# A change to a kernel

A Trainium2 kernel in raw Bass. Each change is traced through the code before it is run; then its result is given, and at the end why.

## The inputs

From the reference program:

~~~python
D_MODEL = 1024
BATCH = 1
SEQ = 512
DEPTH = 1
MLSTM_HEADS = 4
MLSTM_HEAD_DIM = D_MODEL // MLSTM_HEADS
MLSTM_WIDTH = MLSTM_HEADS * MLSTM_HEAD_DIM
MLSTM_CONV = 4
MLSTM_CHUNK = 128
ATTN_GROUPS = ((128, 1), (512, 4), (2048, 16))
ATTN_HEADS_PER_GROUP = 8
ATTN_HEAD_DIM = 64
ATTN_N_GROUPS = len(ATTN_GROUPS)
ATTN_HEADS = ATTN_N_GROUPS * ATTN_HEADS_PER_GROUP
ATTN_WIDTH = ATTN_HEADS * ATTN_HEAD_DIM
ATTN_OUT = ATTN_HEADS_PER_GROUP * ATTN_HEAD_DIM
ATTN_BLOCK = 128
N_BUCKETS = 32
MAX_DISTANCE = 2048
D_FF = -(-8 * D_MODEL // (3 * 256)) * 256
EPS = 1e-6
IN_SIZES = (MLSTM_WIDTH, MLSTM_WIDTH, MLSTM_WIDTH, 2 * MLSTM_HEADS, MLSTM_WIDTH,
            ATTN_WIDTH, ATTN_WIDTH, ATTN_WIDTH, 2 * D_MODEL)
IN_WIDTH = sum(IN_SIZES)
GLA_HEADS = 4
GLA_DK = 128
GLA_DV = 256
GLA_GATE_RANK = 16
GLA_TAU = 16.0
GLA_CHUNK = 64
NSA_HEADS = 8
NSA_GROUPS = 2
NSA_REP = NSA_HEADS // NSA_GROUPS
NSA_DH = 64
NSA_CMP_LEN = 32
NSA_CMP_STRIDE = 16
NSA_SLC_LEN = 64
def setup_inputs(seed=0):
    out = dict(first_inputs(seed))
    for name, value in second_inputs(seed + 1).items():
        if name != "x":
            out[name + "_2"] = value
    return out
def setup_inputs(seed=0):
    import zlib
    import numpy as np
    out = dict(_drawn_inputs(seed))
    spreads = {}
    factors = {'conv_b': 5.586, 'mlstm_norm_g': 4.632, 'nsa_cmp_pe_k_2': 29.98, 'norm_ffn_g': 3.435}
    for name, (base, spread) in spreads.items():
        noise = np.random.default_rng([zlib.crc32(name.encode()), seed]).standard_normal(out[name].shape)
        drawn = base * np.exp(spread * noise) if base else spread * noise
        out[name] = jnp.asarray(drawn.astype(out[name].dtype))
    for name, factor in factors.items():
        out[name] = (out[name] * factor).astype(out[name].dtype)
    return out
~~~

## The kernel

This version passes the check below. Parts that the changes do not touch are left out, as marked.

~~~python
import numpy as np
import concourse.bass as bass
from concourse import mybir
from contextlib import ExitStack
D = 1024
S = 512
DFF = 2816
NR = 3
NW = 3
FFN_PARTS = [(0, 8), (8, 16), (16, 22)]
EPS = 1e-6
NEG = -1e30
# ... lines 13 to 21 left out
_at = 0
for _name, _n in [("ident", 128), ("big", 128), ("mean", 128), ("sel", 512), ("ba", 512), ("bc", 124),
                  ("m01", 124), ("glam", 128), ("unfold", 128), ("strip", 4),
                  ("residue", 4)]:
# ... lines 26 to 31 stand in the diff
        u.append((name, j, k0, k))
    def ffn(sfx):
        for a, b in FFN_PARTS:
            for t in range(a, b):
                add("gate" + sfx, t)
# ... lines 37 to 61 left out
        add("gb", j)
    for j in range(8):
        add("pb", j, 0, 4)
    for j in range(8):
# ... lines 66 to 84 stand in the diff
    for j in range(8):
        add("mn", j)
    for j in range(8):
        add("pn", j, 0, 4)
# ... lines 89 to 99 left out
SB = [2, 3, 4]
OB = 7
NSA_PARTS = [(0, (0, 1)), (3, (0,)), (3, (1,)), (2, (0,)), (2, (1,)), (1, (0, 1))]
def unit_of(name, j=0, k0=0):
    return AT[(name, j, k0)]
class Signal:
    def __init__(self, sem, reached, by=1):
        self.sem, self.reached, self.by, self.n = sem, reached, by, 0
    def next(self, *name):
        self.n += self.by
        self.named(*name)
        return self.sem, self.by
    def named(self, *name):
        assert self.reached.setdefault(name, (self.sem, self.n)) == (self.sem, self.n), name
# ... lines 114 to 116 left out
    def wait_ge(self, sem, value):
        if sem is not None and self.passed.get(id(sem), 0) < value:
            self.passed[id(sem)] = value
            self.eng.wait_ge(sem, value)
# ... lines 121 to 123 left out
class Order:
    def __init__(self):
        self.ring, self.taken, self.turn = [0, 1, 2, 3], 0, 0
        self.holder, self.bank, self.before, self.later = {}, {}, {}, []
        self.turns_apart = False
    def hold(self, bank, *key):
        self.bank[key], self.before[key] = bank, self.holder.get(bank)
        self.holder[bank] = key
# ... lines 132 to 134 left out
    def turn_bank(self, *key):
        self.hold(5 + self.turn % 2, *key)
        self.turn += 1
    def none(self, *a):
        pass
    start = load = split = products = evict = after = fold = spread = none
    ones = gates_1 = gates_2 = bias_vector = store_vectors = gate_columns = none
# ... lines 142 to 149 stand in the diff
class Fill:
    def __init__(self, e, work, points):
        self.e, self.work, self.points = e, list(work), points
        self.total, self.q, self.acc, self.done = 4 * sum(isinstance(x, int) for x in self.work), 0, 0, 0
    def step(self):
        e = self.e
        while self.work:
            it = self.work[0]
            if isinstance(it, int):
                if self.q < 4:
                    quarter(e, it, self.q)
                    if self.q == 3:
# ... lines 162 to 178 stand in the diff
        for _ in range(n):
            self.step()
            self.done += 1
    def __call__(self, w=1):
        self.acc += w * self.total / self.points
        while self.done < int(self.acc + 1e-6):
            self.step()
            self.done += 1
    def drain(self, last=False):
        while self.work:
            self.step()
        if last:
            flush_all(self.e)
def flush(e, turns=True):
    for _ in range(len(e.later)):
        what, i, part = e.later.pop(0)
        if what == "unit":
            name = UNITS[i][0]
            if name in TOKENS and part == 1:
                if not turns:
                    e.later.append((what, i, part))
                    continue
                e.turn_bank("tokens", i)
            e.after(i, part)
            if part < PARTS[name]:
                e.later.append(("unit", i, part + 1))
        elif what == "decay":
            e.decay(i, part)
            if part < 2:
                e.later.append(("decay", i, part + 1))
        elif what == "log_sigmoids":
            e.log_sigmoids_end()
            e.decay(0, 0)
            e.later.append(("decay", 0, 1))
        elif what == "final":
            e.final_norm(i)
            if i < 7:
                e.later.append(("final", i + 1, 1))
def flush_all(e):
    while e.later:
        flush(e)
# ... lines 220 to 235 left out
def unit(e, i):
    nk = UNITS[i][3]
    ahead(e, i)
    e.sum_bank("sum", i)
    if nk == 6:
        e.products(i, range(6))
    else:
        e.products(i, range(nk // 2))
        flush(e)
        e.products(i, range(nk // 2, nk))
    flush(e)
    evict(e, i)
def lead(e, a, norm, last=True):
# ... lines 249 to 288 left out
def mlstm(e):
# ... lines 290 to 304 left out
    e.ring = [0, 1]
    at = 7
    for h in range(4):
        n = 8 if h < 3 else 11
        fill = Fill(e, range(at, at + n), 15)
# ... lines 310 to 329 left out
        fill.drain(h == 3)
# ... lines 331 to 334 left out
def attention_blocks(e):
    items = [(hp, b) for hp in range(4) for b in range(4)]
    at, e.turns_apart = unit_of("qa", 1), True
    for m, (hp, b) in enumerate(items):
        if b == 0:
            n = 9 if hp < 3 else 8
            fill = Fill(e, range(at, at + n), 4 if hp < 3 else 7)
            at += n
        if hp and b == 0:
            fill.quarters(2)
            e.hold(OB, "pv", hp - 1, 3)
            e.attention_out(hp - 1, 3)
        fill(0.5)
        if hp and b == 0:
            e.choose_strips(hp - 1)
# ... lines 350 to 355 stand in the diff
        if hp and b == 0:
            e.hold(4, "unfolded", hp - 1)
            e.unfold(hp - 1)
        if hp and b == 1:
            merge(e, hp - 1)
        if b:
            e.hold(OB, "pv", hp, b - 1)
            e.attention_out(hp, b - 1)
# ... lines 364 to 370 stand in the diff
    e.hold(4, "unfolded", 3)
    e.unfold(3)
    e.hold(OB, "pv", 3, 3)
    e.attention_out(3, 3)
    fill()
    merge(e, 3)
    fill.drain(True)
# ... lines 378 to 384 left out
    e.ring = [0, 1, 2, 3]
# ... lines 386 to 391 left out
    e.ring = [0, 1]
# ... lines 393 to 395 left out
    e.ring = [0, 1, 2, 3]
# ... lines 397 to 401 left out
def ffn(e, sfx, norm):
    e.enter_ffn(sfx)
    at = unit_of("gate" + sfx)
    for a, b in FFN_PARTS:
# ... lines 406 to 409 left out
        for i in range(at, at + n + 8):
            unit(e, i)
        at += n + 8
def gla(e):
    e.enter_gla()
    at = unit_of("small2")
    lead(e, at, "n3")
    for h in range(4):
# ... lines 418 to 467 stand in the diff
    items = [(i, *x) for i in range(4) for x in [(), *NSA_PARTS]]
    fill = Fill(e, range(at, at + 24), len(items) + 1.5)
    def ask(it):
        for hd in (0, 1):
            e.hold(SB[hd], "nqk", it, hd)
# ... lines 473 to 490 left out
    for m, it in enumerate(items):
# ... lines 492 to 509 left out
    fill.drain(True)
    e.split_yn(3)
    e.ring = [0, 1, 2, 3]
# ... lines 513 to 540 left out
def build(nc, xT_d, wst_d, con_d, col_d, relb_d, oh_d, wa2_d, w1_d, w2_d, out_d, scr_d):
# ... lines 542 to 547 left out
    with ExitStack() as ctx:
# ... lines 549 to 561 left out
        PS = ctx.enter_context(nc.psum_tensor("PS", [128, 8, 512], f32))
# ... lines 563 to 568 left out
        def signal(name, by=1):
# ... lines 570 to 572 left out
        def at(*name):
            return reached[name] if counted else reached.get(name, (None, 0))
# ... lines 575 to 581 left out
        pe_done = {n: signal("pe_" + n) for n in ("norm", "mlstm", "attn", "gla", "nsa")}
        act_done = {n: signal("act_" + n) for n in ("norm", "mlstm", "attn", "ffn", "gla", "nsa")}
        dve_done = {n: signal("dve_" + n) for n in ("norm", "mlstm", "attn", "ffn", "gla", "nsa")}
        pool_done = {n: signal("pool_" + n) for n in ("norm", "mlstm", "ffn", "gla")}
# ... lines 586 to 589 left out
        wa2_in, w1_in, w2_in = signal("wa2_in", 16), signal("w1_in", 16), signal("w2_in", 16)
        out_done = [signal(f"out_done{i}", 16) for i in range(2)]
        V = A = T = G = S = Mute()
        def f(ap):
            return ap.bitcast(f32)
        def col(name, j=0, p0=0, p1=128, n=1):
            return COL[p0:p1, COLS[name] + j:COLS[name] + j + n]
# ... lines 597 to 600 left out
        def ident(n=128):
            return con("ident", 0, n, 0, n)
        def part(a, n):
            assert a + n <= 20224
            return AR[:, a:a + n]
        def parts(a, *sizes):
            out = []
            for n in sizes:
                out.append(part(a, n))
                a += n
            return out
        def heads_of(ap, t=4):
            return ap.rearrange("p (t e) -> p t e", t=t)
# ... lines 614 to 633 left out
        ST = [stats[:, 48 * i:48 * i + 48].rearrange("p (x k b i) -> p x k b i", x=3, k=2, b=4) for i in range(2)]
# ... lines 635 to 637 left out
        gb3 = SLOT[0][:, 0:4096].rearrange("p (j t) -> p j t", j=8)
        sgt = SS[0][:, 0:512]
        EB0, EB1, ENB0, ENB1, EKD0, EKD1, NQ0, NQ1, NQ2, NQ3, NKC, NVC, NKS, NKW, NVS, NVW = parts(0, *[512] * 16)
        EB, ENB, EKD, NQ = [EB0, EB1], [ENB0, ENB1], [EKD0, EKD1], [NQ0, NQ1, NQ2, NQ3]
# ... lines 642 to 651 stand in the diff
        kcT, vcs = part(2080, 32), part(2112, 128)
        ZZ, EE = [EB[0]] + NQ[0:3], [ENB[0], NKS, NKW, NVS]
        glam = con("glam").bitcast(i32)
        glam4 = bass.AP(glam.tensor, glam.offset, [list(glam.ap[0]), [0, 4], [1, 128]])
        NPC, Sc, nst = parts(0, 1024, 248, 64)
# ... lines 657 to 721 left out
        class Sync(Order):
            def start(s):
# ... lines 724 to 728 left out
                S.dma_start(C[:, :], con_d).then_inc(*con_in.next("con"))
                S.dma_start(tab[0:32, :], relb_d).then_inc(*table_in.next("tab"))
                S.dma_start(oh[0:33, :], oh_d).then_inc(*table_in.next("oh"))
                s.load(3)
                s.load(4)
            def load(s, i):
                name, j, k0, nk = UNITS[i]
                if i >= NR:
                    sp.wait_ge(*at("lo", i - NR))
                d = S.dma_start(RAW[:, i % NR, 0:nk * 128], wst_d[i, :, 0:nk * 128])
                d.then_inc(*raw_in[i % NR].next("raw", i))
            def store_vectors(s):
                sp.wait_ge(*at("free", "vector", 2))
                d = S.dma_start(scr_d.rearrange("g h i -> h g i"), vecs[0:24, :].rearrange("p (g i) -> p g i", g=3))
                d.then_inc(*vector_out.next("vectors"))
            def enter_attention(s):
                sp.wait_ge(*at("vectors"))
                sp.wait_ge(*at("summed", 3, 3))
            def load_bias(s, hp):
                if hp > 1:
                    sp.wait_ge(*at("free", "qk", hp - 2, 3, 0))
                for i in (0, 1):
                    for g, a, n in ((2, 0, 128), (1, 128, 128), (0, 256, 256)):
                        src = bass.AP(scr_d.tensor, scr_d.offset + (g * 32 + 2 * hp + i) * 384, [[1, 128], [1, n]])
                        d = S.dma_start(BI[hp % 2][:, 512 * i + a:512 * i + a + n], src)
                        d.then_inc(*bias_in[hp % 2].next("bias", hp, i, g))
            def attention_softmax(s, hp, b):
                if b == 3 and hp < 2:
                    s.load_bias(hp + 2)
            def enter_gla(s):
# ... lines 759 to 769 stand in the diff
                    S.dma_start(out_d[:, j, :], XT[:, j, :]).then_inc(*out_done[0].next("out", j))
            def finish(s):
                sp.wait_ge(*at("out", 6))
                sp.wait_ge(*at("out", 7))
        class Tensor(Order):
            def free(s, *key):
                if s.before[key]:
                    pe.wait_ge(*at("free", *s.before[key]))
            def products(s, i, ks):
# ... lines 779 to 781 left out
                for k in ks:
# ... lines 783 to 790 left out
                    if k == nk - 1:
                        m.then_inc(*unit_sum.next("unit", i))
            def fold(s, norm):
# ... lines 794 to 802 left out
                t.then_inc(*pe_done["norm"].next("folded", norm))
# ... lines 804 to 918 left out
            def attention_out(s, hp, b):
# ... lines 920 to 924 left out
                blocks = [(0, 0, b - 1, b > 0, False), (0, 128, b, b == 0, True), (1, 256, b, True, False),
# ... lines 926 to 931 left out
                t.then_inc(*pe_done["attn"].next("pv", hp, b))
            def unfold(s, hp):
# ... lines 934 to 936 left out
                t.then_inc(*pe_done["attn"].next("unfolded", hp))
            def shares(s, hp):
                pe.wait_ge(*at("share", hp))
                for x in (0, 1):
# ... lines 941 to 947 left out
                    t.then_inc(*pe_done["attn"].next("shared", hp, x))
            def log_sigmoids(s):
                pe.wait_ge(*at("wa2"))
                pe.wait_ge(*at("alpha"))
                for h in range(4):
# ... lines 953 to 955 left out
                    t.then_inc(*pe_done["gla"].next("ls_sum", h))
            def gla_scores(s, h):
                b = s.bank["attn", h]
                s.free("attn", h)
                pe.wait_ge(*at("free", "sum", unit_of("gq", h)))
                pe.wait_ge(*at("free", "sum", unit_of("gk", h)))
                for t_ in range(4):
                    o = t_ * 128
# ... lines 964 to 1003 stand in the diff
                for m in range(16):
                    for c in (0, 1):
                        if m == 0:
                            pe.wait_ge(*at("w1", c))
                            pe.wait_ge(*at("blocks", c))
                        t = T.matmul(PS[64 * c:64 * c + 64, b, 0:62], W1[c][:, 64 * m:64 * m + 64],
                                     BLK[c][:, 62 * m:62 * m + 62], start=m == 0, stop=m == 15)
                t.then_inc(*pe_done["gla"].next("hidden"))
            def compress_out(s):
                b = s.bank["compressed",]
                s.free("compressed")
                pe.wait_ge(*at("w2"))
                pe.wait_ge(*at("free", "compress"))
                for g in (0, 1):
                    T.matmul(PS[64 * g:64 * g + 64, b, 0:31], w2s[0:64, 0:64], hid[0:64, 31 * g:31 * g + 31], start=True,
                             stop=True)
                for g in (0, 1):
                    t = T.matmul(PS[0:31, b, 128 + 64 * g:192 + 64 * g], hid[64:128, 31 * g:31 * g + 31],
                                 w2s[64:128, 192:256], start=True, stop=True)
                t.then_inc(*pe_done["gla"].next("compressed"))
            def nsa_scores(s, it):
                i, n, branches = it
                W = 128 * (n + 1)
                pe.wait_ge(*at("free", "sum", unit_of("kw")))
# ... lines 1028 to 1034 left out
                t.then_inc(*pe_done["nsa"].next("scored", it))
            def few_scores(s, it):
                pe.wait_ge(*at("free", "sum", unit_of("kw")))
                pe.wait_ge(*at("free", "compressed"))
# ... lines 1039 to 1045 left out
                t.then_inc(*pe_done["nsa"].next("scored", it))
            def nsa_turn(s, it, hd):
# ... lines 1048 to 1053 left out
                t.then_inc(*pe_done["nsa"].next("p_turned", it, hd))
# ... lines 1055 to 1084 left out
        class Scalar(Order):
# ... lines 1086 to 1203 left out
            def split_ya(s, h):
                for j in (0, 1):
                    act.wait_ge(*at("free", "hm", h, j))
                    t = A.activation(AH[:, 2 * h + j, :], ya[j], ACT.Copy, scale=1.0)
                    t.then_inc(*act_done["mlstm"].next("ya", "hi", 2 * h + j))
            def attention_softmax(s, hp, b):
                act.wait_ge(*at("max", hp, b))
                for i in (0, 1):
                    for x, a in ((0, score_column(b)), (2, 256)):
                        P = SS[b % 2][:, 512 * i + a:512 * i + (512 if x else 256)]
                        t = A.activation(P, P, ACT.Exp, bias=ST[hp % 2][:, x, 0, b, i:i + 1],
                                         accum_out=ST[hp % 2][:, x, 1, b, i:i + 1])
                t.then_inc(*act_done["attn"].next("p", hp, b))
            def attention_turn(s, hp, b, i):
                if i:
# ... lines 1219 to 1221 left out
                    t.then_inc(*act_done["attn"].next("free", "turn", hp, b, i))
            def attention_out(s, hp, b):
# ... lines 1224 to 1226 left out
                t.then_inc(*act_done["attn"].next("free", "pv", hp, b))
            def unfold(s, hp):
                act.wait_ge(*at("below", hp))
                A.activation(e_x, e_x, ACT.Exp).then_inc(*act_done["attn"].next("weight", hp))
            def split_yb(s, hp):
                act.wait_ge(*at("yb", hp))
                t = A.activation(AH[:, hp, :], yb, ACT.Copy, scale=1.0)
                t.then_inc(*act_done["attn"].next("yb", "hi", hp))
            def log_sigmoids(s):
                for h in range(4):
                    act.wait_ge(*at("ls_abs", h))
                    A.activation(EE[h], EE[h], ACT.Exp, scale=-1.0).then_inc(*act_done["gla"].next("ls_exp", h))
                for h in range(4):
                    act.wait_ge(*at("ls_exp", h))
                    t = A.activation(EE[h], EE[h], ACT.Ln, bias=col("one"))
                    t.then_inc(*act_done["gla"].next("ls_ln", h))
            def decay(s, h, p):
                z, e, w = EB[h % 2], ENB[h % 2], EKD[h % 2]
                if p == 0:
                    act.wait_ge(*at("scan", h))
                    A.activation(z, w, ACT.Exp, scale=1.0 / 16).then_inc(*act_done["gla"].next("decay_q", h))
                    A.activation(e, w, ACT.Exp, scale=-1.0 / 16).then_inc(*act_done["gla"].next("decay_k", h))
# ... lines 1249 to 1259 stand in the diff
                    t = A.activation(HH[:, 2 * h + j, :], yf[j], ACT.Copy, scale=1.0)
                    t.then_inc(*act_done["gla"].next("yg", "hi", 2 * h + j))
            def compress(s):
                act.wait_ge(*at("hidden"))
                t = A.activation(th3[:, 0:62], PS[:, s.bank["compress",], 0:62], ACT.Tanh, scale=0.5)
                t.then_inc(*act_done["gla"].next("hidden_tanh"))
            def nsa_softmax(s, it):
# ... lines 1267 to 1269 left out
                for hd in (0, 1):
# ... lines 1271 to 1273 left out
                    t.then_inc(*act_done["nsa"].next("p", it, hd))
            def few_softmax(s, it):
                act.wait_ge(*at("below", it))
                A.activation(Sc, Sc, ACT.Exp).then_inc(*act_done["nsa"].next("p", it))
            def nsa_turn(s, it, hd):
                n = len(it[2]) * (it[1] + 1) * 128
                if hd == 0:
                    act.wait_ge(*at("p_turned", it, hd))
                    t = A.activation(NPT[:, 0:n], PS[:, s.bank["nturn", it, hd], 0:n], ACT.Copy, scale=1.0)
                    t.then_inc(*act_done["nsa"].next("free", "nturn", it, hd))
            def few_turn(s, it, hd):
# ... lines 1285 to 1287 left out
                t.then_inc(*act_done["nsa"].next("free", "nturn", it, hd))
            def keep_yn(s, i):
                act.wait_ge(*at("pv", i))
                t = A.activation(NQ[i], PS[:, s.bank["npv", i], :], ACT.Copy, scale=1.0)
                t.then_inc(*act_done["nsa"].next("free", "npv", i))
            def split_yn(s, j):
                act.wait_ge(*at("free", "npv", j))
                act.wait_ge(*at("unit", unit_of("pg", 7)))
                t = A.activation(HH[:, j, :], NQ[j], ACT.Copy, scale=1.0)
                t.then_inc(*act_done["nsa"].next("yn", "hi", j))
# ... lines 1298 to 1306 left out
        class Vector(Order):
# ... lines 1308 to 1364 left out
            def evict(s, i):
# ... lines 1366 to 1385 left out
                elif name in ("pa", "pg"):
                    gate = unit_of({"pa": "ga", "pg": "mg"}[name], j)
# ... lines 1388 to 1391 left out
                elif name in ("pb", "pn"):
                    gate, M = (unit_of("gb", j), MG3) if name == "pb" else (unit_of("mn", j), NM3)
# ... lines 1394 to 1400 left out
                elif name == "out":
                    dve.wait_ge(*at("unit", i))
# ... lines 1403 to 1406 left out
                elif name in ("up", "up2"):
                    x, XH, XL = ("f", HH, HL) if name == "up" else ("f2", AH, AL)
                    a, p = j // 8 * 8, ffn_tile(name, j, 2)
                    dve.wait_ge(*at("unit", i))
# ... lines 1411 to 1413 left out
                elif name == "down":
                    last = unit_of("down", j, k0 - 8) if k0 else unit_of("out", j)
                    dve.wait_ge(*at("unit", i))
                    dve.wait_ge(*at("free", "sum", last))
# ... lines 1418 to 1421 left out
                elif name == "down2":
                    dve.wait_ge(*at("unit", i))
# ... lines 1424 to 1432 left out
                elif name == "gv":
                    s.scaled(i, vtm).then_inc(*bank_read.next(*free))
                elif name == "gq":
                    dve.wait_ge(*at("unit", i))
                    dve.wait_ge(*at("eb", j))
                    t = V.scalar_tensor_tensor(out=qe[j % 2], in0=src, scalar=float(128 ** -0.5), in1=EB[j % 2],
                                               op0=ALU.mult, op1=ALU.mult)
                    t.then_inc(*bank_read.next(*free))
                elif name == "gk":
# ... lines 1442 to 1448 stand in the diff
                elif name == "gr":
                    s.scaled(i, rr[:, j % 2 * 512:j % 2 * 512 + 512]).then_inc(*bank_read.next(*free))
                elif name == "nq":
                    s.scaled(i, NQ[j], scale=0.125).then_inc(*bank_read.next(*free))
                elif name in ("kc", "vc", "ks", "kw"):
                    dst = {"kc": NKC, "vc": NVC, "ks": NKS, "kw": NKW}[name]
                    s.scaled(i, dst).then_inc(*bank_read.next(*free))
                elif name in ("vs", "vw"):
                    s.scaled(i, vtm).then_inc(*bank_read.next(*free))
# ... lines 1458 to 1476 left out
            def after(s, i, p):
# ... lines 1478 to 1487 left out
                elif name in ("om", "ga", "gb", "mg", "mn"):
                    x = gate_tile(i)
                    dve.wait_ge(*at("tanh", i))
                    V.tensor_scalar(x, x, 0.5, 0.5, ALU.mult, ALU.add).then_inc(*dve_done["attn"].next("gate", i))
# ... lines 1492 to 1494 left out
                elif name == "gr":
# ... lines 1496 to 1498 left out
                    t.then_inc(*dve_done["gla"].next("gate", i))
# ... lines 1500 to 1504 left out
                    s.kept(i, name, j)
            def kept(s, i, name, j):
                if name == "va":
                    s.slot_free(j % 4)
# ... lines 1509 to 1517 stand in the diff
            def ones(s):
                for v in hv:
                    t = V.memset(heads_of(v)[:, :, 256:257], 1.0)
                t.then_inc(*dve_done["mlstm"].next("ones"))
                V.memset(tab[32:33, :], NEG).then_inc(*dve_done["mlstm"].next("neg"))
            def gates_1(s):
# ... lines 1524 to 1526 left out
                V.tensor_scalar(r0, r0, col("bif", 0, 0, 4), None, ALU.add, ALU.bypass).then_inc(
                    *dve_done["mlstm"].next("gate_i2"))
                dve.wait_ge(*at("free", "sum", 2))
                V.tensor_scalar(r1, r1, col("bif", 1, 0, 4), None, ALU.add, ALU.bypass).then_inc(
# ... lines 1531 to 1651 left out
                V.tensor_tensor(norm_x, t_x[:, 0:8], t_x[:, 8:16], ALU.add).then_inc(*dve_done["attn"].next("whole", hp))
# ... lines 1653 to 1669 left out
                V.tensor_tensor(yb, yb, OT[:, 0, :], ALU.add).then_inc(*dve_done["attn"].next("yb", hp))
                s.rest_of("yb", AH, AL, hp, yb)
            def enter_gla(s):
                V.memset(reset, 1.0).then_inc(*dve_done["gla"].next("reset_1"))
                dve.wait_ge(*at("reset_1"))
                V.memset(reset.rearrange("p (n c) -> p n c", c=64)[:, :, 0:1], 0.0).then_inc(
                    *dve_done["gla"].next("reset"))
            def log_sigmoids(s):
                for h in range(4):
                    dve.wait_ge(*at("ls_sum", h))
                    t = V.tensor_scalar(ZZ[h], PS[:, s.bank["ls", h], :], col("balpha", h), None, ALU.add, ALU.bypass)
                    t.then_inc(*dve_done["gla"].next("free", "ls", h))
                    dve.wait_ge(*at("free", "ls", h))
                    t = V.scalar_tensor_tensor(out=EE[h], in0=ZZ[h], scalar=-1.0, in1=ZZ[h], op0=ALU.mult, op1=ALU.max)
                    t.then_inc(*dve_done["gla"].next("ls_abs", h))
            def log_sigmoids_end(s):
                V.memset(attn, 0.0).then_inc(*dve_done["gla"].next("attn_zero"))
                for h in range(4):
                    dve.wait_ge(*at("ls_ln", h))
                    t = V.scalar_tensor_tensor(out=ZZ[h], in0=ZZ[h], scalar=0.0, in1=EE[h], op0=ALU.min, op1=ALU.subtract)
                    t.then_inc(*dve_done["gla"].next("ls", h))
            def decay(s, h, p):
                z, e, w = EB[h % 2], ENB[h % 2], EKD[h % 2]
                w3 = w.rearrange("p (n c) -> p n c", c=64)
                if p == 0:
                    dve.wait_ge(*at("ls", h))
                    dve.wait_ge(*at("reset"))
                    V.tensor_tensor_scan(w, reset, ZZ[h], 0.0, ALU.mult, ALU.add).then_inc(
                        *dve_done["gla"].next("scan", h))
                elif p == 1:
                    dve.wait_ge(*at("decay_k", h))
                    V.tensor_copy(dec[:, 8 * h:8 * h + 8], z.rearrange("p (n c) -> p n c", c=64)[:, :, 63:64]).then_inc(
                        *dve_done["gla"].next("dec", h))
                    V.tensor_tensor(w3, w3[:, :, 63:64].to_broadcast([128, 8, 64]), w3, ALU.subtract).then_inc(
                        *dve_done["gla"].next("rest", h))
                    dve.wait_ge(*at("free", "spread", "n3"))
                    dve.wait_ge(*at("dec", h))
                    V.tensor_tensor(z, z, RB, ALU.mult).then_inc(*dve_done["gla"].next("eb", h))
                    V.tensor_tensor(e, e, RB, ALU.mult).then_inc(*dve_done["gla"].next("enb", h))
                else:
                    dve.wait_ge(*at("decay_kd", h))
                    V.tensor_tensor(w, w, RB, ALU.mult).then_inc(*dve_done["gla"].next("ekd", h))
            def final_norm(s, j):
                dve.wait_ge(*at("free", "spread", "n4"))
                V.scalar_tensor_tensor(out=XT[:, j, :], in0=XT[:, j, :], scalar=col("final_g", j), in1=R1, op0=ALU.mult,
                                       op1=ALU.mult).then_inc(*dve_done["gla"].next("x", "final", j))
            def gla_scores(s, h):
                dve.wait_ge(*at("scored", h))
# ... lines 1718 to 1749 stand in the diff
                    s.rest_of("yg", HH, HL, 2 * h + j, yf[j])
            def compress_blocks(s, c):
                src, pe_ = ((NKC, "pek"), (NVC, "pev"))[c]
                dve.wait_ge(*at("free", "sum", unit_of(("kc", "vc")[c])))
                for x in (0, 1):
                    pex = col(pe_, 0, 64 * x, 64 * x + 64, 16)
                    peb = bass.AP(pex.tensor, pex.offset, [list(pex.ap[0]), [1, 16], [0, 31]])
                    for g in (0, 1):
                        own = src[64 * g:64 * g + 64, :]
                        win = bass.AP(own.tensor, own.offset + x, [list(own.ap[0]), [2, 16], [16, 31]])
                        dst = BLK[c][64 * x:64 * x + 64, :].rearrange("p (m g n) -> p m g n", m=16, g=2)[:, :, g, :]
                        t = V.tensor_tensor(dst, win, peb, ALU.add)
                t.then_inc(*dve_done["gla"].next("blocks", c))
            def compress(s):
                x, h = th3[:, 0:62], hid[:, 0:62]
                dve.wait_ge(*at("hidden_tanh"))
                V.tensor_scalar(x, x, 0.5, 0.5, ALU.mult, ALU.add).then_inc(*dve_done["gla"].next("hidden_sig"))
                dve.wait_ge(*at("hidden_sig"))
                V.tensor_tensor(h, x, PS[:, s.bank["compress",], 0:62], ALU.mult).then_inc(
                    *dve_done["gla"].next("free", "compress"))
            def compress_out(s):
                b = s.bank["compressed",]
                dve.wait_ge(*at("compressed"))
                V.tensor_copy(kcT[:, 0:31], PS[:, b, 0:31])
                V.tensor_copy(vcs[0:31, :], PS[0:31, b, 128:256]).then_inc(*dve_done["gla"].next("free", "compressed"))
# ... lines 1775 to 1862 left out
        class Pool(Order):
# ... lines 1864 to 1869 left out
            def add_up(s, norm, n):
# ... lines 1871 to 1877 left out
                t.then_inc(*pool_done["norm"].next("acc", norm, n))
# ... lines 1879 to 1886 left out
            def fold(s, norm):
                pool.wait_ge(*at("free", "fold", norm))
                t = G.tensor_tensor(RC[:, 0:4], RC[:, 0:4], col("nhalf", 0, n=4), ALU.pow)
                t.then_inc(*pool_done["norm"].next("root", norm))
            def two_folds(s):
# ... lines 1892 to 1894 left out
                t.then_inc(*pool_done["norm"].next("root", "n4"))
# ... lines 1896 to 1898 left out
            def evict(s, i):
# ... lines 1900 to 1902 left out
                elif name in ("gate", "gate2"):
# ... lines 1904 to 1906 left out
                    t.then_inc(*pool_done["ffn"].next("silu2", i))
# ... lines 1908 to 1912 left out
            def rms(s, dst, src, scale, done, *name):
                G.tensor_scalar(dst, src, scale, EPS, ALU.mult, ALU.add).then_inc(*done.next(*name, "mean"))
                pool.wait_ge(*at(*name, "mean"))
                G.tensor_tensor(dst, dst, col("nhalf", 0, n=dst.shape[1]), ALU.pow).then_inc(*done.next(*name))
            def numerators(s, h, t_):
                if t_ == 2:
                    pool.wait_ge(*at("aggr", h, 2))
                    s.rms(rs_m[:, 0:3], var[:, 0:3], 1.0, pool_done["mlstm"], "rs_m", h, 0)
# ... lines 1921 to 1929 stand in the diff
                    G.tensor_tensor(XT[:, j, :], XT[:, j, :], TMP[name][j % 2], ALU.add).then_inc(
                        *pool_done["norm"].next("x", name, j))
        sp = pe = act = dve = pool = Waits(Mute())
# ... lines 1933 to 1937 left out
        V, A, T, G, S = nc.vector, nc.scalar, nc.tensor, nc.gpsimd, nc.sync
        sp, act, pool, dve, pe = Waits(S), Waits(A), Waits(G), Waits(V), Waits(T)
# ... lines 1940 to 2047 left out
def kernel(**inputs):
# ... lines 2049 to 2067 left out
    w1 = np.stack([inputs[k][0].reshape(16, 2, 64, 64) for k in ("nsa_cmp_w1_k_2", "nsa_cmp_w1_v_2")])
# ... lines 2069 to 2079 left out
~~~

## The check

Each version is built for the chip and then run in the instruction-level simulator with its race detector on. The run must end, and the outputs must be finite and agree with the reference within bounds. A version can fail by a data race, a semaphore race, a deadlock, NaN or inf, wrong values, a read of memory that it has not written, or a refusal by the build. The simulator fills memory that was never written with NaN and refuses most reads of bytes that still belong to an earlier tile.

## Change 1, to the kernel above

~~~diff
--- before.py
+++ after.py
@@ -26,6 +26,12 @@
     CON[_name] = _at
     _at += _n
 NCON = _at
+GLA_FIRST = [("gv", 0), ("gv", 1), ("gr", 0), ("gr", 1), ("gq", 0), ("gk", 0), ("gv", 2)]
+GLA_UNITS = [([("gv", 3), ("gq", 1)], [("gk", 1), ("gv", 4)]),
+             ([("gv", 5), ("gq", 2), ("gr", 2)], [("gr", 3), ("gk", 2), ("gv", 6)]),
+             ([("gv", 7), ("gq", 3), ("gr", 4)], [("gr", 5), ("gk", 3), ("kc", 0)]),
+             ([("vc", 0), ("gr", 6), ("gr", 7)], [("nq", 0), ("nq", 1)],
+              [("nq", 2), ("nq", 3), ("ks", 0), ("kw", 0), ("vs", 0), ("vw", 0)])]
 def unit_order():
     u = []
     def add(name, j, k0=0, k=8):
@@ -66,19 +72,8 @@
         add("out", j)
     ffn("")
     add("small2", 0)
-    for h in range(4):
-        g = [("gv", 2 * h), ("gv", 2 * h + 1), ("gq", h), ("gk", h)]
-        if h == 0:
-            g[2:2] = [("gr", 0), ("gr", 1)]
-        if h > 1:
-            g[0:0] = [("gr", 2 * h - 2), ("gr", 2 * h - 1)]
-        for n, j in g:
-            add(n, j)
-    add("gr", 6)
-    add("gr", 7)
-    for n in ("kc", "vc", "nq", "ks", "kw", "vs", "vw"):
-        for i in range(4 if n == "nq" else 1):
-            add(n, i)
+    for n, j in GLA_FIRST + [x for h in range(4) for w in GLA_UNITS[h] for x in w]:
+        add(n, j)
     for j in range(8):
         add("mg", j)
         add("pg", j)
@@ -142,8 +137,8 @@
     spread_max = scores = numerators = last_norm = gated = split_ya = none
     enter_attention = load_bias = attention_scores = attention_softmax = attention_turn = attention_out = none
     choose_strips = unfold = shares = split_yb = enter_ffn = two_folds = two_spreads = fold_part = enter_gla = log_sigmoids = log_sigmoids_end = none
-    decay = final_norm = gla_scores = gla_update = gla_out = gla_state = gla_scale = gla_square = gla_gated = none
-    split_yg = compress_blocks = compress = compress_out = none
+    decay = final_norm = gla_scores = gla_updates = gla_states = gla_outs = gla_gated = none
+    split_yg = compress_load = compress_blocks = compress = compress_out = none
     enter_nsa = nsa_scores = nsa_softmax = nsa_scale = nsa_turn = nsa_out = none
     few_scores = few_softmax = few_scale = few_turn = few_out = keep_yn = split_yn = none
     post_factor = post_norm = post_next = post_add = finish = none
@@ -162,17 +157,9 @@
                         evict(e, it)
                     self.q += 1
                     return
-            elif it[0] == "compress":
-                e.turn_bank("compress")
-                e.compress()
             elif it[0] == "decay":
                 e.decay(it[1], 0)
                 e.later.append(("decay", it[1], 1))
-            elif it[0] == "blocks":
-                e.compress_blocks(it[1])
-            elif it[0] == "compressed":
-                e.turn_bank("compressed")
-                e.compress_out()
             self.work.pop(0)
             self.q = 0
     def quarters(self, n):
@@ -350,6 +337,7 @@
         fill(0.5)
         if hp < 3 and b == 3:
             fill.drain()
+        flush(e, b < 3)
         if m + 1 < len(items):
             ask(e, *items[m + 1])
             e.attention_softmax(*items[m + 1])
@@ -364,7 +352,6 @@
         for i in (0, 1):
             e.turn_bank("turn", hp, b, i)
             e.attention_turn(hp, b, i)
-        flush(e)
     fill(0.5)
     e.choose_strips(3)
     fill(0.5)
@@ -418,50 +405,53 @@
         e.sum_bank("ls", h)
     e.log_sigmoids()
     e.later.append(("log_sigmoids", 0, 1))
-    for i in range(at + 3, at + 7):
-        unit(e, i)
-    flush_all(e)
+    for n, j in GLA_FIRST[2:]:
+        unit(e, unit_of(n, j))
     e.later.append(("final", 0, 1))
-    at += 7
+    e.ring = [0, 1]
     for h in range(4):
-        e.ring = [0, 1]
+        gla_turned(e, h)
         if h < 3:
-            n = 6 if h else 4
-            r = 2 if h else 0
-            work = [*range(at, at + r), ("decay", h + 1), *range(at + r, at + n)]
-        else:
-            n = 2
-            work = [at, at + 1, unit_of("kc"), unit_of("vc"), ("blocks", 0), ("blocks", 1), unit_of("nq", 0),
-                    unit_of("nq", 1), ("compress",), unit_of("nq", 2), unit_of("nq", 3), ("compressed",)]
-            work += [unit_of(n_) for n_ in ("ks", "kw", "vs", "vw")]
-        at += n
-        fill = Fill(e, work, 20)
-        e.hold(SB[0], "attn", h)
+            e.decay(h + 1, 0)
+            e.later.append(("decay", h + 1, 1))
+        units(e, GLA_UNITS[h][0])
+        for x in (0, 1):
+            e.hold(SB[x], "o", h, x)
+        e.gla_outs(h)
+        if h == 3:
+            e.compress_load()
+            e.compress_blocks(0)
+            e.compress_blocks(1)
+        units(e, GLA_UNITS[h][1])
+    gla_turned(e, 4)
+    last = GLA_UNITS[3][2]
+    units(e, last[:2])
+    e.turn_bank("compress")
+    e.compress()
+    units(e, last[2:4])
+    e.turn_bank("compressed")
+    e.compress_out()
+    units(e, last[4:])
+def units(e, names):
+    Fill(e, [unit_of(n, j) for n, j in names], 1).drain()
+def gla_turned(e, h):
+    if h < 4:
+        e.turn_bank("attn", h)
         e.gla_scores(h)
-        fill(2)
-        for t in range(4):
-            for n in (2 * t, 2 * t + 1):
-                if n < 7:
-                    e.hold(SB[1 + n % 2], "update", h, n)
-                    e.gla_update(h, n)
-            fill()
-            if t:
-                e.gla_scale(h, t - 1)
-            e.hold((OB, SB[0])[t % 2], "o", h, t)
-            e.gla_out(h, t)
-            for n in (2 * t, 2 * t + 1):
-                e.gla_state(h, n)
-                fill()
-            e.gla_square(h, t)
-        e.gla_scale(h, 3)
-        fill(3)
-        for j in range(2):
-            e.turn_bank("on", h, j)
-        e.gla_gated(h)
-        fill()
-        e.split_yg(h)
-        fill()
-        fill.drain(h == 3)
+    if h:
+        e.turn_bank("on", h - 1, 0)
+        e.gla_gated(h - 1, 0)
+    if h < 4:
+        for x in range(4):
+            e.hold((*SB, OB)[x], "update", h, x)
+        e.gla_updates(h)
+    if h:
+        e.turn_bank("on", h - 1, 1)
+        e.gla_gated(h - 1, 1)
+    if h < 4:
+        e.gla_states(h)
+    if h:
+        e.split_yg(h - 1)
 def nsa(e):
     e.enter_nsa()
     at = unit_of("mg")
@@ -642,10 +632,12 @@
         BLK = [part(0, 992), part(1024, 992)]
         W1 = [part(6144, 1024), part(7168, 1024)]
         nsa_at = 8192
-        (qe0, qe1, ke0, ke1, kdt0, kdt1, gv0, gv1, kd, vtm, rr, St0, St1, on, gst, yf_g, th2, wa2, alr, dec, reset, hid,
-         th3, w2s) = parts(nsa_at, 512, 512, 512, 512, 512, 512, 1024, 1024, 512, 512, 1024, 256, 256, 1024, 32, 512,
+        (qe0, qe1, ke0, ke1, kdt0, kdt1, gv0, gv1, kd, vtm, rr, on, gst, yf_g, th2, wa2, alr, dec, reset, hid,
+         th3, w2s) = parts(nsa_at, 512, 512, 512, 512, 512, 512, 1024, 1024, 512, 512, 1024, 1024, 32, 512,
                            512, 512, 512, 32, 512, 64, 64, 256)
-        qe, ke, kdt, gv, St = [qe0, qe1], [ke0, ke1], [kdt0, kdt1], [gv0, gv1], [St0, St1]
+        qe, ke, kdt, gv = [qe0, qe1], [ke0, ke1], [kdt0, kdt1], [gv0, gv1]
+        St = [part(6144 + 256 * n, 256) for n in range(7)]
+        UPDATE = [(0, 0), (1, 0), (0, 256), (1, 256), (2, 0), (3, 0), (2, 256)]
         attn = alr
         gts = kd
         yf = [yf_g, wa2]
@@ -759,11 +751,10 @@
                 sp.wait_ge(*at("free", "sum", unit_of("gate", 0)))
                 S.dma_start(wa2[0:16, :], wa2_d).then_inc(*wa2_in.next("wa2"))
                 S.dma_start(w2s, w2_d).then_inc(*w2_in.next("w2"))
-            def gla_gated(s, h):
-                if h == 0:
-                    sp.wait_ge(*at("ls", 3))
-                    for c in (0, 1):
-                        S.dma_start(W1[c], w1_d[c]).then_inc(*w1_in.next("w1", c))
+            def compress_load(s):
+                sp.wait_ge(*at("across", 3, 1))
+                for c in (0, 1):
+                    S.dma_start(W1[c], w1_d[c]).then_inc(*w1_in.next("w1", c))
             def post_next(s, name, j):
                 if name == "fpost2" and j % 2 == 0:
                     sp.wait_ge(*at("x", name, j))
@@ -964,40 +955,40 @@
                     t = T.matmul(PS[:, b, o:o + 128], ke[h % 2][:, o:o + 128], qe[h % 2][:, o:o + 128], start=True,
                                  stop=True)
                 t.then_inc(*pe_done["gla"].next("scored", h))
-            def gla_update(s, h, n):
-                b, pb, t_ = s.bank["update", h, n], 64 * (n % 2), n // 2
-                s.free("update", h, n)
+            def gla_updates(s, h):
                 pe.wait_ge(*at("free", "tokens", unit_of("gk", h)))
                 pe.wait_ge(*at("free", "tokens", unit_of("gv", 2 * h)))
                 pe.wait_ge(*at("free", "tokens", unit_of("gv", 2 * h + 1)))
-                t = T.matmul(PS[:, b, 0:256], kdt[h % 2][pb:pb + 64, t_ * 128:(t_ + 1) * 128],
-                             heads_of(gv[h % 2])[pb:pb + 64, t_, :], start=True, stop=True)
-                t.then_inc(*pe_done["gla"].next("update", h, n))
-            def gla_out(s, h, t_):
-                b = s.bank["o", h, t_]
-                s.free("o", h, t_)
+                for x in range(4):
+                    s.free("update", h, x)
+                for n in range(7):
+                    x, c = UPDATE[n]
+                    pb, t_ = 64 * (n % 2), n // 2
+                    t = T.matmul(PS[:, s.bank["update", h, x], c:c + 256], kdt[h % 2][pb:pb + 64, t_ * 128:(t_ + 1) * 128],
+                                 heads_of(gv[h % 2])[pb:pb + 64, t_, :], start=True, stop=True)
+                    t.then_inc(*pe_done["gla"].next("update", h, n))
+            def gla_outs(s, h):
                 pe.wait_ge(*at("free", "attn", h))
-                for p0, p1, whole in ((0, 128, False),) if t_ else ((0, 64, True), (64, 128, False)):
-                    t = T.matmul(PS[p0:p1, b, 0:256], attn[:, t_ * 128 + p0:t_ * 128 + p1], heads_of(gv[h % 2])[:, t_, :],
-                                 start=True, stop=whole)
-                t.then_inc(*pe_done["gla"].next("inside", h, t_))
-            def gla_state(s, h, n):
-                if n == 0:
-                    return
-                b, pb = s.bank["o", h, n // 2], 64 * (n % 2)
-                pe.wait_ge(*at("free", "update", h, n - 1))
-                t = T.matmul(PS[pb:pb + 64, b, 0:256], qe[h % 2][:, n * 64:n * 64 + 64], St[(n - 1) % 2], start=False,
-                             stop=True)
-                t.then_inc(*pe_done["gla"].next("across", h, n))
-            def gla_gated(s, h):
-                pe.wait_ge(*at("free", "o", h, 3))
-                for j in (0, 1):
-                    b = s.bank["on", h, j]
-                    s.free("on", h, j)
-                    for q in range(4):
-                        t = T.transpose(PS[:, b, q * 128:(q + 1) * 128],
-                                        on[:, q * 256 + j * 128:q * 256 + j * 128 + 128], ident())
-                    t.then_inc(*pe_done["gla"].next("on_turned", h, j))
+                for x in (0, 1):
+                    s.free("o", h, x)
+                for t_ in range(4):
+                    T.matmul(PS[:, s.bank["o", h, t_ // 2], t_ % 2 * 256:t_ % 2 * 256 + 256],
+                             attn[:, t_ * 128:(t_ + 1) * 128], heads_of(gv[h % 2])[:, t_, :], start=t_ % 2 == 0, stop=False)
+                pe.wait_ge(*at("state", h, 6))
+                for n in range(1, 8):
+                    t_, pb = n // 2, 64 * (n % 2)
+                    t = T.matmul(PS[pb:pb + 64, s.bank["o", h, t_ // 2], t_ % 2 * 256:t_ % 2 * 256 + 256],
+                                 qe[h % 2][:, n * 64:n * 64 + 64], St[n - 1], start=False, stop=n in (2, 3, 6, 7))
+                    if n in (3, 7):
+                        t.then_inc(*pe_done["gla"].next("across", h, n // 4))
+            def gla_gated(s, h, j):
+                b = s.bank["on", h, j]
+                pe.wait_ge(*at("free", "o", h, 1))
+                s.free("on", h, j)
+                for q in range(4):
+                    t = T.transpose(PS[:, b, q * 128:(q + 1) * 128], on[:, q * 256 + j * 128:q * 256 + j * 128 + 128],
+                                    ident())
+                t.then_inc(*pe_done["gla"].next("on_turned", h, j))
             def compress(s):
                 b = s.bank["compress",]
                 s.free("compress")
@@ -1249,11 +1240,13 @@
                 elif p == 1:
                     act.wait_ge(*at("rest", h))
                     A.activation(w, w, ACT.Exp, scale=1.0 / 16).then_inc(*act_done["gla"].next("decay_kd", h))
-            def gla_square(s, h, t_):
-                act.wait_ge(*at("across", h, 2 * t_ + 1))
-                t = A.activation(on[:, t_ * 256:(t_ + 1) * 256], PS[:, s.bank["o", h, t_], 0:256], ACT.Square,
-                                 accum_out=gst[:, t_:t_ + 1])
-                t.then_inc(*act_done["gla"].next("squared", h, t_))
+            def gla_outs(s, h):
+                for t_ in range(4):
+                    act.wait_ge(*at("across", h, t_ // 2))
+                    t = A.activation(on[:, t_ * 256:(t_ + 1) * 256],
+                                     PS[:, s.bank["o", h, t_ // 2], t_ % 2 * 256:t_ % 2 * 256 + 256], ACT.Square,
+                                     accum_out=gst[:, t_:t_ + 1])
+                t.then_inc(*act_done["gla"].next("squared", h))
             def split_yg(s, h):
                 for j in (0, 1):
                     act.wait_ge(*at("free", "on", h, j))
@@ -1442,7 +1435,7 @@
                     dve.wait_ge(*at("unit", i))
                     dve.wait_ge(*at("enb", j))
                     if j > 1:
-                        dve.wait_ge(*at("across", j - 2, 7))
+                        dve.wait_ge(*at("across", j - 2, 1))
                     V.tensor_tensor(ke[j % 2], src, ENB[j % 2], ALU.mult)
                     dve.wait_ge(*at("ekd", j))
                     V.tensor_tensor(kd, src, EKD[j % 2], ALU.mult).then_inc(*bank_read.next(*free))
@@ -1509,9 +1502,9 @@
                 elif name == "vm" and j > 3:
                     dve.wait_ge(*at("summed", j // 2 - 2, 3))
                 elif name == "gv" and j > 3:
-                    dve.wait_ge(*at("across", j // 2 - 2, 7))
+                    dve.wait_ge(*at("across", j // 2 - 2, 1))
                 elif name == "gk" and j > 1:
-                    dve.wait_ge(*at("across", j - 2, 7))
+                    dve.wait_ge(*at("across", j - 2, 1))
                 dve.wait_ge(*at("turned", i))
                 t = V.tensor_copy(unit_tokens(i)[1], heads_of(PS[:, s.bank["tokens", i], :]))
                 t.then_inc(*dve_done["mlstm"].next("free", "tokens", i))
@@ -1718,32 +1711,35 @@
                 dve.wait_ge(*at("attn_zero"))
                 V.copy_predicated(heads_of(attn), glam4, heads_of(PS[:, s.bank["attn", h], :])).then_inc(
                     *dve_done["gla"].next("free", "attn", h))
-            def gla_state(s, h, n):
-                if n == 7:
-                    return
-                src = PS[:, s.bank["update", h, n], 0:256]
-                dve.wait_ge(*at("update", h, n))
-                if n == 0:
-                    t = V.tensor_copy(St[0], src)
-                else:
-                    if n > 1:
-                        dve.wait_ge(*at("across", h, n - 1))
-                    dve.wait_ge(*at("dec", h))
-                    dve.wait_ge(*at("free", "update", h, n - 1))
-                    t = V.scalar_tensor_tensor(out=St[n % 2], in0=St[(n - 1) % 2], scalar=dec[:, 8 * h + n:8 * h + n + 1],
-                                               in1=src, op0=ALU.mult, op1=ALU.add)
-                t.then_inc(*dve_done["gla"].next("free", "update", h, n))
-            def gla_scale(s, h, t_):
-                dve.wait_ge(*at("rs_g", h, t_))
-                V.tensor_scalar(on[:, t_ * 256:(t_ + 1) * 256], PS[:, s.bank["o", h, t_], 0:256], gst[:, 8 + t_:9 + t_],
-                                0.5, ALU.mult, ALU.mult).then_inc(*dve_done["gla"].next("free", "o", h, t_))
-            def gla_gated(s, h):
-                for j in (0, 1):
-                    dve.wait_ge(*at("on_turned", h, j))
-                    dve.wait_ge(*at("gate", unit_of("gr", 2 * h + j)))
-                    t = V.scalar_tensor_tensor(out=yf[j], in0=PS[:, s.bank["on", h, j], :], scalar=col("glag", j),
-                                               in1=rr[:, j * 512:(j + 1) * 512], op0=ALU.mult, op1=ALU.mult)
-                    t.then_inc(*dve_done["gla"].next("free", "on", h, j))
+            def gla_states(s, h):
+                dve.wait_ge(*at("dec", h))
+                for n in range(7):
+                    x, c = UPDATE[n]
+                    src = PS[:, s.bank["update", h, x], c:c + 256]
+                    dve.wait_ge(*at("update", h, n if n in (5, 6) else 2 + n % 2 if n < 4 else 6))
+                    if n == 0:
+                        t = V.tensor_copy(St[0], src)
+                    else:
+                        dve.wait_ge(*at("state", h, n - 1))
+                        t = V.scalar_tensor_tensor(out=St[n], in0=St[n - 1], scalar=dec[:, 8 * h + n:8 * h + n + 1],
+                                                   in1=src, op0=ALU.mult, op1=ALU.add)
+                    t.then_inc(*dve_done["gla"].next("state", h, n))
+                    if n in (2, 3, 5, 6):
+                        dve_done["gla"].named("free", "update", h, x)
+            def gla_outs(s, h):
+                dve.wait_ge(*at("rs_g", h))
+                for t_ in range(4):
+                    t = V.tensor_scalar(on[:, t_ * 256:(t_ + 1) * 256],
+                                        PS[:, s.bank["o", h, t_ // 2], t_ % 2 * 256:t_ % 2 * 256 + 256],
+                                        gst[:, 8 + t_:9 + t_], 0.5, ALU.mult, ALU.mult)
+                    if t_ % 2:
+                        t.then_inc(*dve_done["gla"].next("free", "o", h, t_ // 2))
+            def gla_gated(s, h, j):
+                dve.wait_ge(*at("on_turned", h, j))
+                dve.wait_ge(*at("gate", unit_of("gr", 2 * h + j)))
+                t = V.scalar_tensor_tensor(out=yf[j], in0=PS[:, s.bank["on", h, j], :], scalar=col("glag", j),
+                                           in1=rr[:, j * 512:(j + 1) * 512], op0=ALU.mult, op1=ALU.mult)
+                t.then_inc(*dve_done["gla"].next("free", "on", h, j))
             def split_yg(s, h):
                 for j in (0, 1):
                     dve.wait_ge(*at("free", "on", h, j))
@@ -1921,9 +1917,9 @@
             def last_norm(s, h):
                 pool.wait_ge(*at("aggr", h, 3))
                 s.rms(rs_m[:, 3:4], var[:, 3:4], 1.0, pool_done["mlstm"], "rs_m", h, 1)
-            def gla_square(s, h, t_):
-                pool.wait_ge(*at("squared", h, t_))
-                s.rms(gst[:, 8 + t_:9 + t_], gst[:, t_:t_ + 1], 1.0 / 256, pool_done["gla"], "rs_g", h, t_)
+            def gla_outs(s, h):
+                pool.wait_ge(*at("squared", h))
+                s.rms(gst[:, 8:12], gst[:, 0:4], 1.0 / 256, pool_done["gla"], "rs_g", h)
             def post_add(s, name, j):
                 if j not in ON_DVE[name]:
                     pool.wait_ge(*at("post", name, j))
~~~

### Trace

1. Hunks in order.
   - `GLA_FIRST` and `GLA_UNITS` replace the loop that ordered the gla units.
   - The stub names in `Order` change, and `Fill` loses its compress, blocks and compressed items.
   - The attention loop moves `flush(e)` from the tail to before `ask`, as `flush(e, b < 3)`.
   - `gla` is rewritten around `units` and `gla_turned`, using PSUM banks 2, 3, 4, 7 (held), 5/6 (turn) and 0/1 (ring).
   - The arena loses `St0, St1`. `St` becomes seven tiles at 6144+256n, and later buffers move down 512.
   - The W1 load moves to `compress_load`.
   - PE, ACT, DVE and Pool bodies become `gla_updates`, `gla_outs`, `gla_states` and `gla_gated(h, j)`. `across` becomes (h, 0) and (h, 1).

2. Unit list. gv: 0,1,2 first, then 3,4,5,6,7. gr: 0,1 first, then 2,3,4,5,6,7. gq and gk: 0 first, then 1,2,3. kc and vc come before gr 6,7; after them come nq 0..3, ks, kw, vs, vw. Each appears once, and `unit_of` finds positions by name. `units` ends just before `mg`, where `nsa` restarts, so no unit is lost or duplicated.

3. Is gq0 evicted before `eb` is issued, now that `flush_all` is gone? `unit` flushes twice per unit. gr0 issues `log_sigmoids_end` with `decay(0,0)`, then `decay(0,1)`. gr1 issues `decay(0,2)`. gq0 comes after those. gk0's tokens are turned in the flushes of gv2, before `gla_updates(0)` waits for them. For a later head, `decay(h+1,0)` is issued, then `units(e, GLA_UNITS[h][0])` begins with a gv and only then gq. The `quarter` body is left out; the earlier fills relied on it for flushing too. `gla_states(h)` needs `dec` h, from the previous window.

4. Row tiles in `gla_updates`. Matmul n uses partitions 64*(n%2), so n even and n odd are different row tiles. The Trainium skill's PSUM page warns that different row tiles must not write one bank at once. `UPDATE` gives n=0,2 to x=0 (bank 2), n=1,3 to x=1 (bank 3), n=4,6 to x=2 (bank 4) and n=5 to x=3 (bank 7). No bank mixes rows. A second `start=True` at column 256 clears bits only; n=0's data stays and receives no further accumulation.

5. Does DVE read a bank that PE still writes? The waits are n=0: update 2; n=1: update 3; n=2: 2; n=3: 3; n=4: 6; n=5: 5; n=6: 6. Each is the last write of its bank. The `named("free", "update", h, x)` calls fall at n=2 (x 0), 3 (x 1), 5 (x 3) and 6 (x 2), the last reader of each bank. `named` takes the count just produced by `next("state", h, n)`.

6. Output groups. Bank 2 holds t=0,1 and bank 3 holds t=2,3. t=0 starts over 128 partitions, clearing all four quadrants. t=1 has `start=False` at columns 256..511, whose bits are clear, so it overwrites. n=1 adds at partitions 64..127, column 0; n=2 and n=3 add at column 256 on the two halves; n=4..7 do the same in bank 3. Chunk 0 has no earlier state, so it needs no add. Is every part closed? Stops at n=2,3 cover both halves of bank 2, and 6,7 those of bank 3. Columns 0..255 of partitions 0..63 have no stop of their own, but n=2 closes the same bank and quadrants. Bits follow bank and quadrant, so the values are right.

7. ACT squares t=0,1 after `across(h,0)`, incremented at n=3, while PE writes bank 3. t=2,3 wait for `across(h,1)`. DVE scales after `rs_g`, which follows `squared(h)` from the last ACT instruction, so ACT and DVE never meet in a bank. Matmuls complete in program order, so one increment suffices. ACT overwrites `on` for h only after PE passed the transposes of h-1, which are earlier in its queue.

8. `St` reuse. `gla_states(h)` on DVE follows `gla_outs(h-1)`, whose `rs_g` wait implies `across(h-1,1)`. PE waits `state, h, 6` before all reads. Tiles 6144..7935 alias `EE[1..3]`; DVE has waited `ls_ln` and read them in `log_sigmoids_end` before the first `St` write. Each state step waits `state, h, n-1`.

9. Double buffers. gq3 writes `qe[1]` in window 2, after DVE passed `rs_g` of head 1. gk3 waits `across(1,1)`. gv4 waits `across(0,1)`, issued before its window. `rr`: gr2 follows `gla_gated(0,0)` on DVE and gr3 follows `gla_gated(0,1)`. `attn` is rewritten after the previous `rs_g`. `yf` depends on `rest_of`, which is left out but was already relied on.

10. Turn banks in `gla_turned(h)`: attn takes one, on(h-1,0) the other, on(h-1,1) the first again and waits `free attn h`. DVE issues its `gla_scores` read ahead of both gates, so no cycle forms. Update banks wait for `free o` of h-1 or updates of h-1, both earlier on DVE.

11. W1 against `St`. Sync waits `across(3,1)` before the DMA. Does that block weights PE needs first? PE reaches that point using units of `GLA_UNITS[3][0]`, whose loads precede it in the sync order. BLK 0..991 and 1024..2015 overlap EB and ENB, last read by gq3 and gk3 on DVE earlier. ks and kw write 6144..7167 after DVE `compress` waited `hidden_tanh`, which follows all W1 reads. nq2 and nq3, evicted earlier, lie at 4096..5119.

12. The arena shift. The new list ends at 19392, below 20224. wa2 is now 17440 and w2s 19136, loaded during the first FFN after gate 0. Whether a left-out absolute `part` sits there cannot be read; nothing printed does.

13. Tail of `gla`. The old `drain(h == 3)` called `flush_all`; the new tail does not. The token part of vw therefore stays in `later` when `nsa` starts. Does anything need it sooner? The first item is the few-key one, whose printed waits are kw and compressed, and `NPC, Sc, nst` lie at 0..1335, away from `vtm` at 13824. Fill steps flush it in the first items. Whether a left-out nsa buffer overwrites `vtm` before that is not visible. This remains a risk, not a finding.

14. Attention. With b == 3, `flush(e, False)` runs the other parts and keeps tokens in `later`. At the next b == 0 `flush(e, True)` turns them, before `attention_out(hp, 0)` at b == 1. The final `drain(True)` empties the list. `slot_free` is left out, so its wait cannot be traced in the new place.

15. Pool: `rms` on `gst[:, 8:12]` uses four columns of `nhalf`, the width `fold` already takes. It reads SBUF only, as GpSimd must.

16. Weighing. No printed line gives a fault. The riskiest new access is the seven-tile `St` in memory shared with EE and W1, closed by `pe.wait_ge(*at("state", h, 6))` and `sp.wait_ge(*at("across", 3, 1))`. The pending vw tokens at the start of `nsa`, and the moved attention flush, are the residual risks; a race or deadlock there would be the likeliest failure. The forecast is a pass.

Verdict before the run: it passes the check (chance of passing: 70 in 100).

### Result

The version failed with a semaphore race.

~~~text
SemaphoreRace: PE (I-12846) waits for semaphore $142 w1_in >= 16, which can be met by SP (I-509) (incremented it to 16) and also by SP (I-510) (incremented it to 32): on hardware the wait may pass after either.
~~~

## Trying a fix

The two W1 DMAs of `compress_load`, I-509 and I-510 on SP, share `w1_in`. Each adds 16, so `at("w1", 0)` is 16 and `at("w1", 1)` is 32. PE's first wait in `compress`, I-12846, asks for 16. Both DMAs are issued back to back after `across, 3, 1`, neither waits for the other, and their packets may spread over engines. The second one's increments can therefore help to reach 16 while part of `W1[0]` is missing. The shared count is older than the change. Before it, both loads left in head 0 after `ls, 3`, and likely had finished, in an order visible to PE, long before `compress`. Moving them to head 3 set the race off. The first W1 read has to wait for a count that includes both increments. Waiting for 32 needs no further semaphore; undoing the move would put the weights back over `St`. `wa2_in` and `w2_in` carry one DMA each.

~~~diff
--- before.py
+++ after.py
@@ -996,5 +996,5 @@
                     for c in (0, 1):
                         if m == 0:
-                            pe.wait_ge(*at("w1", c))
+                            pe.wait_ge(*at("w1", 1))
                             pe.wait_ge(*at("blocks", c))
                         t = T.matmul(PS[64 * c:64 * c + 64, b, 0:62], W1[c][:, 64 * m:64 * m + 64],
~~~

The wait is now for 32, the total of the only two increments of `w1_in`, so no uncounted increment remains; the second pass through the loop asks for the same count and emits nothing. No cycle arises, since `compress_load` waits only for `across, 3, 1`, which PE has already passed, and the weight loads ahead of it in the sync order wait for nothing that needs W1. No semaphore or space is added. The remaining risk is a fault that this one hid, such as vw's pending tokens at the start of `nsa`. Chance of passing: 77 in 100.

The patched version passed the check.

The run confirms that the wait for both increments removes the race; the patched version was not run on a chip. It is a cure. It gives up the overlap of a single matmul (m = 0, c = 0) with the arrival of `W1[1]`. "The first W1 read has to wait for a count that includes both increments" is too strong: a semaphore per load would also do. The pass met none of the feared vw faults. What protected the old kernel was a guess.

## Why change 1 failed

The rule is in the Trainium skill's DMA page: with two DMAs in flight on one semaphore, a wait below their total does not show that the first has landed. Before the change both loads likely had finished in an order visible to PE; this is an inference. On a chip, the m = 0, c = 0 matmul could read bytes of `W1[0][:, 0:64]` before they land, over old `St[0]` data. The wait for 32 covers the later matmuls.

The trace in hindsight. Step 11 is incomplete. It asked "Does that block weights PE needs first?" and checked what the load overwrites and who overwrites W1 later, but never quoted the consumer, `pe.wait_ge(*at("w1", c))`, nor its value. The printed `signal("w1_in", 16)`, `next("w1", c)` in a loop of two and the wait for c = 0 give 16 of a possible 32, with no SP wait between the two DMAs. Those facts held in the passing kernel too; together with the load now issued shortly before its use, they point to the race before any run.

Step 16 drew the false conclusion, "No printed line gives a fault": `sp.wait_ge(*at("across", 3, 1))` closes only the overwrite of `St` by the load, not the read of W1 after it. The residual risks it ranked highest, the pending vw tokens of step 13 and the moved attention flush of step 14, are unchanged in the patched version, which met no failure there in the simulator.

To carry over. When a change adds or moves DMAs that share a semaphore, or moves their consumer, write down the value of each consumer wait and every increment that it does not count. Such an increment is safe when it is ordered after the wait, or after the increments that the wait counted. Otherwise, unless the loads have already finished in an order visible to the waiting engine, the wait identifies no single DMA; that the same wait passed the check with the loads further from their use does not settle it.
